# A change to a kernel

A Trainium2 kernel in Tile for eight cores. Each change is traced through the code before it is run; then its result is given, and at the end why.

## The inputs

From the reference program:

~~~python
D_MODEL = 1024
BATCH = 1
SEQ = 1024
DEPTH = 2
HEAD_DIM = 64
N_A_LAYERS = DEPTH // 2
N_B_LAYERS = DEPTH - N_A_LAYERS
MEM_LEN = 256
MEM_HEADS = 4
MEM_W = MEM_HEADS * HEAD_DIM
CONV_W = D_MODEL - MEM_W
CONV_K = 31
NSA_HEADS = (D_MODEL - MEM_W) // HEAD_DIM
NSA_W = NSA_HEADS * HEAD_DIM
NSA_KV_GROUPS = 2
HEADS_PER_GROUP = NSA_HEADS // NSA_KV_GROUPS
CMP_L = 32
CMP_STRIDE = 16
CMP_HID = 256
SEL_L = 64
N_SEL = 16
WIN = 512
Q_BLOCK = 128
D_FF = 4 * D_MODEL
KV_W = 6 * NSA_KV_GROUPS * HEAD_DIM
A_IN_W = 2 * CONV_W + MEM_W
B_IN_W = NSA_W + MEM_W + 3 * NSA_HEADS
kernel_name = 'yoco_conformer_nsa_hybrid'
~~~

The reference program's inputs, by name, type and shape, before any split over the cores:

~~~text
x: bfloat16 [1, 1024, 1024]
mem: bfloat16 [1, 256, 1024]
norm_mix_g: bfloat16 [2, 1024]
norm_mlp_g: bfloat16 [2, 1024]
mem_norm_g: bfloat16 [1024]
w_mem_kv: bfloat16 [2, 1024, 512]
mem_q_norm_g: bfloat16 [2, 64]
mem_k_norm_g: bfloat16 [2, 64]
w_out: bfloat16 [2, 1024, 1024]
w_mlp_in: bfloat16 [2, 1024, 4096]
w_mlp_out: bfloat16 [2, 4096, 1024]
a_w_in: bfloat16 [1, 1024, 1792]
a_b_glu: bfloat16 [1, 1536]
a_dw: bfloat16 [1, 31, 768]
a_dw_b: bfloat16 [1, 768]
a_ln_g: bfloat16 [1, 768]
a_ln_b: bfloat16 [1, 768]
b_w_in: bfloat16 [1, 1024, 1060]
b_gate_b: bfloat16 [1, 36]
b_q_norm_g: bfloat16 [1, 64]
kv_norm_g: bfloat16 [1024]
w_kv: bfloat16 [1024, 768]
k_norm_g: bfloat16 [3, 64]
cmp_pe_k: bfloat16 [32, 64]
cmp_pe_v: bfloat16 [32, 64]
cmp_w1_k: bfloat16 [2048, 256]
cmp_w2_k: bfloat16 [256, 64]
cmp_w1_v: bfloat16 [2048, 256]
cmp_w2_v: bfloat16 [256, 64]
~~~

## The kernel

This version passes the check below. Parts that the changes do not touch are left out, as marked.

~~~python
import numpy as np
import ml_dtypes
from concourse import mybir
import concourse.bass as bass
F32 = mybir.dt.float32
BF = mybir.dt.bfloat16
F16 = mybir.dt.float16
I32 = mybir.dt.int32
AF = mybir.ActivationFunctionType
ALU = mybir.AluOpType
AX = mybir.AxisListType
ALL = [list(range(8))]
NEG = -1.0e30
PAD = -60000.0
def input_shard_spec():
    return {}
def _tables():
    bf = ml_dtypes.bfloat16
    q = np.arange(128)
    causal = np.where(q[None, :] <= q[:, None], 0.0, NEG)
    far = np.where(q[None, :] > q[:, None], 0.0, NEG)
    n = np.arange(64)
    t = np.arange(1024)
    cm = np.where((n[None, :] * 16 + 31 <= t[:, None]) & (n[None, :] < 63), 0.0, NEG)
    cm = cm.reshape(8, 128, 64)
    cmt = np.zeros((8, 128, 128))
    cmt[:, :64, :] = cm.transpose(0, 2, 1)
    percore = np.concatenate([cm, cmt], axis=2)
    par = np.zeros((128, 2, 64))
    for p in range(2):
        par[2 * np.arange(64) + p, p, np.arange(64)] = 1.0
    static_bf = np.concatenate(
# ... lines 33 to 48 stand in the diff
    with es:
        cp = es.enter_context(tc.sbuf_pool(name="cp", bufs=1))
        wk = es.enter_context(tc.sbuf_pool(name="wk", bufs=1))
        pp = es.enter_context(tc.psum_pool(name="pp", bufs=1))
        def big(shape=(128, 2, 512), dt=F32, name="pbig"):
            return pp.tile(list(shape), dt, tag="big", bufs=2, name=name)
        def small(shape=(128, 512), dt=F32, name="psm"):
            return pp.tile(list(shape), dt, tag="sm", bufs=3, name=name)
        def outp(shape=(128, 6, 65), dt=F32, name="po"):
            return pp.tile(list(shape), dt, tag="po", bufs=1, name=name)
        def slot(shape, dt, name):
            return cp.tile(list(shape), dt, tag="r8", bufs=13, name=name)
        def ring(shape, name):
            return slot(shape, BF, name)
# ... lines 63 to 68 stand in the diff
        dma(out=xh[:], in_=x[0, bass.ds((pid * 128 + 992) % 1024, 32), :])
        gb = {}
        def load_g(name, ap):
            t = cp.tile([128, 1024], BF, tag="gb", bufs=2, name="g_" + name)
# ... lines 73 to 89 stand in the diff
        dma(out=pv_rows[18:24, :], in_=ins["a_ln_g"][0, :].rearrange("(r c) -> r c", c=128))
        dma(out=pv_rows[24:30, :], in_=ins["a_ln_b"][0, :].rearrange("(r c) -> r c", c=128))
        fl = cp.tile([128, 8], F32, name="fl")
        dma(out=fl[:], in_=d_fl[bass.ds(pid, 1), :, :].rearrange("o p f -> (o p) f"))
# ... lines 94 to 118 stand in the diff
            dma(out=w[:], in_=ins["w_mem_kv"][l, :, :].rearrange("(k p) n -> p k n", p=128))
            wmk.append(w)
        load_wmk(0)
        aw = []
        for i in range(3):
            w = slot([128, 8, 2, 256], BF, f"aw{i}")
# ... lines 125 to 131 stand in the diff
                G.tensor_copy(w[0:1, 0, 0:1], gate[0])
        def load_wout(l):
            v = ins["w_out"][l, :, :].rearrange("(k p) n -> p k n", p=128)
            us = []
            for i in range(2):
                w = ring([128, 4, 1024], f"wo{l}_{i}")
# ... lines 138 to 141 left out
        def load_mlp(l):
            vi = ins["w_mlp_in"][l, :, :].rearrange("(k p) n -> p k n", p=128)
            vo = ins["w_mlp_out"][l, :, :].rearrange("(f p) n -> p f n", p=128)
            wi, wo = [], []
# ... lines 146 to 150 left out
            for i in range(8):
                w = ring([128, 16, 256], f"wp{l}_{i}")
                touch(w)
                dma(out=w[:], in_=vo[:, (i % 2) * 16 : (i % 2 + 1) * 16, (i // 2) * 256 : (i // 2 + 1) * 256])
                wo.append(w)
            return wi, wo
        mhalf = cp.tile([128, 1], F32, name="mhalf")
# ... lines 158 to 163 stand in the diff
        def rms_rows(src, n, tag):
            p = src.shape[0]
            jk = wk.tile([128, 1024], BF, tag="junk", bufs=2, name="jk")
            ss = wk.tile([128, 1], F32, tag="ss", bufs=4, name="ss")
            S.activation(jk[0:p, 0:n], src, AF.Square, scale=float(n) ** -0.5, accum_out=ss[0:p, :])
            rs = wk.tile([128, 1], F32, tag="rs", bufs=6, name="rs")
            rsqrt(rs[0:p, :], ss[0:p, :], 1e-6)
            return rs
        def norm16(src, rs, g):
            p = src.shape[0]
            h = wk.tile([128, 1024], F16, tag="h16", bufs=2, name="h16")
            V.scalar_tensor_tensor(out=h[0:p, :], in0=src, scalar=rs[0:p, :], in1=g[0:p, :], op0=ALU.mult, op1=ALU.mult)
            return h
        def norm_split(src, rs, g):
            h32 = cp.tile([128, 1024], F32, tag="xres", bufs=2, name="h32")
            V.scalar_tensor_tensor(out=h32[:], in0=src, scalar=rs[:, :], in1=g[:, :], op0=ALU.mult, op1=ALU.mult)
# ... lines 180 to 205 stand in the diff
        h_h = norm16(xh[:], rs_h, gb["mix0"])
        hT = cp.tile([128, 8, 160], F16, tag="hTt", bufs=2, name="hT")
        hTl = cp.tile([128, 8, 128], F16, tag="hTt", bufs=2, name="hTl")
        def transpose8(h, p, evac):
            pt = small([128, 8, 128], F16, "ptr")
            for k in range(8):
                T.transpose(pt[:, k, 0:p], h[0:p, k * 128 : (k + 1) * 128], id16[0:p, 0:p])
            evac(pt)
# ... lines 214 to 218 left out
        transpose8(h_h, 32, lambda pt: V.tensor_copy(hT[:, :, 0:32], pt[:, :, 0:32]))
        pvt = small([128, 256], BF, "pvt")
        T.transpose(pvt[:, 0:30], pv_rows[:, :], idb[0:30, 0:30])
        pv = cp.tile([128, 30], F32, name="pv")
        V.tensor_copy(pv[:], pvt[:, 0:30])
# ... lines 224 to 245 stand in the diff
        pq = small([128, 256], F32, "pq")
        for k in range(8):
# ... lines 248 to 254 stand in the diff
            rs_a = rms_rows(memx[:, a, :], 1024, "mem")
            h_a, h_al = norm_split(memx[:, a, :], rs_a, gb["mem"])
            def ev_mem(pt, dst, a=a):
                V.tensor_copy(dst[:, 0:4, a * 128 : (a + 1) * 128], pt[:, 0:4, :])
                S.copy(dst[:, 4:8, a * 128 : (a + 1) * 128], pt[:, 4:8, :])
            transpose8(h_a, 128, lambda pt: ev_mem(pt, memT))
            transpose8(h_al, 128, lambda pt: ev_mem(pt, memTl))
        Kmem, Vmem = [], []
        def mem_kv(l):
# ... lines 264 to 271 stand in the diff
            for a in range(2):
                asl = slice(a * 128, (a + 1) * 128)
                pm = small([128, 512], F32, "pm")
                for k in range(8):
                    T.matmul(pm[:], memT[:, k, asl], wmk[l][:, k, :], start=(k == 0), stop=(k == 7 and not split), skip_group_check=True)
                if split:
                    for k in range(8):
                        T.matmul(pm[:, 0:256], memTl[:, k, asl], wmk[l][:, k, 0:256], start=False, stop=(k == 7), skip_group_check=True)
                S.copy(vm[:, a, :, 0:64], pm[:, 256:512].rearrange("p (h d) -> p h d", h=4))
# ... lines 281 to 287 stand in the diff
                    for h in range(4):
                        T.transpose(pk[:, h, :], kn[:, h, 0:2, :].rearrange("p a d -> p (a d)"), id16)
                        T.transpose(pl[0:64, h, :], kn[:, h, 2, :], id16)
                    V.tensor_copy(kd[:, :, asl], pk[:])
# ... lines 292 to 298 stand in the diff
                    V.tensor_copy(km[0:64, :, asl], pk[0:64, :, :])
            Kmem.append((kd, km) if split else (km,))
# ... lines 301 to 309 stand in the diff
                for h in range(n):
                    T.transpose(pt[0:64, h, :], q16[:, c0 + h, :], id16)
# ... lines 312 to 318 stand in the diff
            per = (nh + 1) // 2
            for b in range(2):
                pr = small([128, 512], F32, "pr")
                for i in range(per):
                    T.matmul(pr[64:65, i * 128 : (i + 1) * 128], nm[:, b * per + i : b * per + i + 1], id16, start=True, stop=True)
                S.copy(qa[64:65, b * per : (b + 1) * per, :].rearrange("p h q -> p (h q)"), pr[64:65, 0 : per * 128])
            return qa, per
        def weighted(nh, qa, per, tiles, k_of, v_of, mask_of, np_=128):
            po = outp()
            for kt in range(tiles):
                st = big((128, 2, 512), F32, "st")
# ... lines 330 to 335 left out
                pt = wk.tile([128, 2, 384], F16, tag="pt", bufs=3, name="pt")
# ... lines 337 to 347 left out
        def recip_sum(po, nh):
            rc = wk.tile([128, 6], F32, tag="rc", bufs=3, name="rc")
            V.tensor_scalar(out=rc[:, 0:nh], in0=po[:, 0:nh, 64], scalar1=1e-30, scalar2=None, op0=ALU.max)
            V.reciprocal(out=rc[:, 0:nh], in_=rc[:, 0:nh])
            return rc
        def mem_attention(l, qts, out3):
            pairs = list(zip(Kmem[l], qts))
# ... lines 355 to 362 stand in the diff
            pairs[-1] = (Kmem[l][-1], qa)
            po = outp()
            for kt in range(2):
# ... lines 366 to 373 stand in the diff
                    T.matmul(po[:, h, :], pt[:, h // 2, (h % 2) * 128 : (h % 2 + 1) * 128], Vmem[l][:, kt, h, :], start=(kt == 0 and h == 0), stop=(kt == 1), skip_group_check=True)
            rc = recip_sum(po, 4)
            V.tensor_tensor(out=out3, in0=po[:, 0:4, 0:64], in1=rc[:, 0:4].unsqueeze(2).to_broadcast([128, 4, 64]), op=ALU.mult)
        pqt = small([128, 4, 128], F16, "pqt0")
        for h in range(4):
# ... lines 379 to 386 stand in the diff
        ptm = small([128, 8, 128], F16, "ptm")
        for i in range(2):
            T.transpose(ptm[:, i, :], mo[:, 2 * i : 2 * i + 2, :].rearrange("p h d -> p (h d)"), id16)
        V.tensor_copy(mixT[:, 6:8, :], ptm[:, 0:2, :])
        vT = cp.tile([128, 6, 160], F16, tag="v2", name="vT")
        pcv = big((128, 2, 512), F32, "pcv")
        pcf = pcv[:].rearrange("p a b -> p (a b)")
        for b, (c0, c1) in enumerate(((0, 512), (512, 768))):
# ... lines 395 to 412 left out
        V.bn_aggr(out=mv_[:], in_=bst[:].rearrange("p a b -> p (a b)"))
# ... lines 414 to 416 left out
        V.scalar_tensor_tensor(out=nb[:], in0=mv_[:, 0:1], scalar=-1.0, in1=rl[:], op0=ALU.mult, op1=ALU.mult)
        yn = wk.tile([128, 768], F16, tag="h16", bufs=2, name="yn")
        V.tensor_scalar(out=yn[:, 0:384], in0=pcf[:, 0:384], scalar1=mv_[:, 0:1], scalar2=rl[:], op0=ALU.subtract, op1=ALU.mult)
# ... lines 420 to 430 left out
        def out_proj(mixT, wo, xin, name):
            px = big((128, 2, 512), F32, "px")
            for b in range(2):
                for k in range(8):
                    T.matmul(px[:, b, :], mixT[:, k, :], wo[k // 4][:, k % 4, b * 512 : (b + 1) * 512], start=(k == 0), stop=(k == 7))
            xo = cp.tile([128, 1024], F32, tag="xres", bufs=2, name=name)
# ... lines 437 to 447 stand in the diff
                for f in range(4):
                    for k in range(8):
                        T.matmul(ph[:, f, :], wi[u][:, k, f * 128 : (f + 1) * 128], hm[:, k, :], start=(k == 0), stop=(k == 7))
# ... lines 451 to 456 stand in the diff
                    T.matmul(px[:], hid[:, f, :], wo[2 * c + f // 16][:, f % 16, :], start=(f == 0), stop=(f == 31))
                finish(c, px)
        def ev_to(dst):
            def f(pt):
                V.tensor_copy(dst[:, 0:4, :], pt[:, 0:4, :])
                S.copy(dst[:, 4:8, :], pt[:, 4:8, :])
            return f
        mlp0 = load_mlp(0)
        x2 = cp.tile([128, 1024], F32, tag="xres", bufs=2, name="x2")
# ... lines 466 to 473 stand in the diff
        wkvB = cp.tile([128, 8, 256], BF, tag="r4", bufs=3, name="wkvB")
        wbs = [slot([128, 8, 512], BF, f"wb{i}") for i in range(2)]
        wbg = cp.tile([128, 8, 36], BF, name="wbg")
        dma(out=wkvA[:], in_=kvv[:, :, 256:768])
        dma(out=wkvB[:], in_=kvv[:, :, 0:256])
        for i in range(2):
            dma(out=wbs[i][:], in_=bwv[:, :, i * 512 : (i + 1) * 512])
        load_wmk(1)
        dma(out=wbg[:], in_=bwv[:, :, 1024:1060])
        gateb = cp.tile([128, 36], BF, name="gateb")
# ... lines 484 to 490 stand in the diff
            dma(out=w[:], in_=ins["cmp_w1_" + nm_][:, :].rearrange("(k p) n -> p k n", p=128))
            w1.append(w)
            w = cp.tile([128, 2, 64], BF, name="w2" + nm_)
            dma(out=w[:], in_=ins["cmp_w2_" + nm_][:, :].rearrange("(k p) n -> p k n", p=128))
            w2.append(w)
# ... lines 496 to 513 stand in the diff
        csend0 = wk.tile([128, 256], F16, tag="vsend", bufs=3, name="csend0")
        S.copy(csend0[:], pkv[:, 1, 0:256])
        pk = small([128, 4, 128], F16, "pk1")
# ... lines 517 to 523 stand in the diff
                T.matmul(pcs[64 * p : 64 * p + 64, i, :], csend0[:, i * 64 : (i + 1) * 64], par16[:, p * 64 : (p + 1) * 64], start=True, stop=True)
        csend = wk.tile([128, 4, 64], F16, tag="vsend", bufs=3, name="csend")
# ... lines 526 to 536 stand in the diff
        Cg = cp.tile([128, 8, 256], F16, tag="r4", bufs=3, name="Cg")
        def allgather(dst, src, pat="R p f -> S p R f", sizes=None):
            with tc.collective(replica_groups=ALL, shared_outs=[dst], sems=1) as cc:
                (r,) = cc.sems
                inc = cc.remote_dma_broadcast_einops(dst, src, remote_sem=r, repeat=pat, sizes=sizes)
                cc.wait_inc(r, inc, acquire=[dst])
        for i in range(2):
            allgather(Kgs[i][0:64, 7:15, :], ksend[:, 2 * i : 2 * i + 2, :].rearrange("p i t -> p (i t)"))
        allgather(Vg[:, 7:15, :], vsend[:])
        allgather(Cg[:], csend[:].rearrange("p i t -> p (i t)"))
# ... lines 547 to 555 stand in the diff
                T.matmul(pu[:, b, :], hqT[:, k, :], wbs[b][:, k, :], start=(k == 0), stop=(k == 7))
        pg = small([128, 36], F32, "pg")
        for k in range(8):
            T.matmul(pg[:], hqT[:, k, :], wbg[:, k, :], start=(k == 0), stop=(k == 7))
        gates = cp.tile([128, 12, 3], F32, name="gates")
        gf = gates[:].rearrange("p h b -> p (h b)")
        V.tensor_tensor(out=gf, in0=pg[:], in1=gateb[:], op=ALU.add)
# ... lines 563 to 583 stand in the diff
        G.memset(Vw[:, :, :, 64:65], 1.0)
        for g in range(2):
            V.tensor_copy(Vs[:, :, g, 0:64], Vg[:, bass.ds(dv, 8), g * 64 : (g + 1) * 64])
            V.tensor_copy(Vw[:, :, g, 0:64], Vg[:, bass.ds(dv + 3, 5), 128 + g * 64 : 128 + (g + 1) * 64])
        acc = cp.tile([128, 12, 64], F32, tag="c3", name="acc")
        def combine(po, g, br, first):
            rc = recip_sum(po, 6)
            V.tensor_tensor(out=rc[:, 0:6], in0=rc[:, 0:6], in1=gates[:, g * 6 : g * 6 + 6, br], op=ALU.mult)
            dst = acc[:, g * 6 : g * 6 + 6, :]
# ... lines 593 to 595 left out
            else:
                tmp = wk.tile([128, 6, 64], F32, tag="ctmp", bufs=1, name="ctmp")
                V.tensor_tensor(out=tmp[:], in0=po[:, :, 0:64], in1=bc, op=ALU.mult)
                G.tensor_tensor(out=dst, in0=dst, in1=tmp[:], op=ALU.add)
        def branch(br, g, nk, koff, kidx, mask, v_of, mask_of, first):
# ... lines 601 to 613 left out
            qa, per = with_max(qt1, g * 6, 6, m)
            po = weighted(6, qa, per, nk // 128, lambda kt, b: Ka[:, kidx, koff + kt * 128 : koff + (kt + 1) * 128], v_of, mask_of)
            combine(po, g, br, first)
        for g in range(2):
# ... lines 618 to 679 stand in the diff
            for h in range(6):
                T.matmul(ps[:, h, :], qt1[:, g * 6 + h, :], Kc[:, g, :], start=False, stop=(h == 5), skip_group_check=True)
            m = wk.tile([128, 6], F32, tag="m6", bufs=3, name="m6")
            V.tensor_reduce(out=m[:], in_=ps[:], axis=AX.X, op=ALU.max)
            qa, per = with_max(qt1, g * 6, 6, m)
# ... lines 685 to 689 left out
        x3 = out_proj(mixT1, wo1, x2[:], "x3")
        out_v = outs[0][0, :, :].rearrange("(r t) d -> t r d", r=8)
        def fin1(c, px):
            cs = slice(c * 256, (c + 1) * 256)
            ob = wk.tile([128, 256], BF, tag="vsend", bufs=3, name="ob")
            V.tensor_tensor(out=ob[:], in0=px[:], in1=x3[:, cs], op=ALU.add)
# ... lines 696 to 699 stand in the diff
~~~

## The check

Each version is built for the chip and then run in the instruction-level simulator with its race detector on. The run must end, and the outputs must be finite and agree with the reference within bounds. A version can fail by a data race, a semaphore race, a deadlock, NaN or inf, wrong values, a read of memory that it has not written, or a refusal by the build. The simulator fills memory that was never written with NaN and refuses most reads of bytes that still belong to an earlier tile. Tile gives a tile its slot at its first write; tiles of one tag take their slots in the order in which the code first writes them, while other ready work may be reordered; a deadlock over slots is found when the kernel is built.

## Change 1, to the kernel above

~~~diff
--- before.py
+++ after.py
@@ -33,16 +33,21 @@
         [np.eye(128), causal.T, far.T, causal, far, np.ones((128, 128))], axis=1
     ).astype(bf)
     static_h = np.concatenate([np.eye(128), np.ones((128, 128)), par.reshape(128, 128)], axis=1).astype(np.float16)
+    krows = np.zeros((8, 64, 1024), np.float16)
+    krows[:, 0, :] = 1.0
+    for c in range(8):
+        krows[c, 1, : (7 - c) * 128] = PAD
     flags = np.ones((8, 128, 8), np.float32)
     flags[0, :, 0] = 0.0
-    return static_bf, static_h, percore.astype(bf), flags
+    return static_bf, static_h, percore.astype(bf), flags, krows
 def kernel(tc, ins, outs):
     nc = tc.nc
     V, S, G, T = nc.vector, nc.scalar, nc.gpsimd, nc.tensor
-    tb_bf, tb_h, tb_pc, tb_fl = _tables()
+    tb_bf, tb_h, tb_pc, tb_fl, tb_kr = _tables()
     d_bf = nc.inline_tensor(tb_bf, name="tb_bf")
     d_h = nc.inline_tensor(tb_h, name="tb_h")
     d_pc = nc.inline_tensor(tb_pc, name="tb_pc")
+    d_kr = nc.inline_tensor(tb_kr, name="tb_kr")
     d_fl = nc.inline_tensor(tb_fl, name="tb_fl")
     import contextlib
     es = contextlib.ExitStack()
@@ -63,6 +68,11 @@
         pid = nc.sync.partition_id()
         x = ins["x"]
         dma = nc.sync.dma_start
+        dw_rows = wk.tile([31, 768], BF, tag="q16", name="dw_rows")
+        dma(out=dw_rows[:], in_=ins["a_dw"][0, :, :])
+        hb = cp.tile([128, 384], F16, name="hb")
+        dma(out=hb[:], in_=d_h[:, :])
+        id16, ones16, par16 = hb[:, 0:128], hb[:, 128:256], hb[:, 256:384]
         xm = cp.tile([128, 1024], BF, tag="xm", name="xm")
         dma(out=xm[:], in_=x[0, bass.ds(pid * 128, 128), :])
         xh = cp.tile([32, 1024], BF, tag="mixT", name="xh")
@@ -73,17 +83,12 @@
             dma(out=t[:], in_=ap.partition_broadcast(128))
             gb[name] = t
         load_g("mix0", ins["norm_mix_g"][0, :])
-        hb = cp.tile([128, 384], F16, name="hb")
-        dma(out=hb[:], in_=d_h[:, :])
-        id16, ones16, par16 = hb[:, 0:128], hb[:, 128:256], hb[:, 256:384]
         cb = cp.tile([128, 128 * 6], BF, name="cb")
         dma(out=cb[:], in_=d_bf[:, :])
         idb = cb[:, 0:128]
         causT, farT = cb[:, 128:256], cb[:, 256:384]
         caus, far = cb[:, 384:512], cb[:, 512:640]
         onesb = cb[:, 640:768]
-        dw_rows = wk.tile([31, 768], BF, tag="q16", name="dw_rows")
-        dma(out=dw_rows[:], in_=ins["a_dw"][0, :, :])
         pv_rows = cp.tile([30, 128], BF, name="pv_rows")
         dma(out=pv_rows[0:12, :], in_=ins["a_b_glu"][0, :].rearrange("(r c) -> r c", c=128))
         dma(out=pv_rows[12:18, :], in_=ins["a_dw_b"][0, :].rearrange("(r c) -> r c", c=128))
@@ -94,25 +99,21 @@
         dwb = wk.tile([1, 768], BF, tag="ctmp", bufs=1, name="dwb")
         dma(out=dwb[:], in_=ins["a_dw_b"][0:1, :])
         a_w = ins["a_w_in"][0, :, :].rearrange("(k p) n -> p k n", p=128)
+        g_rows = cp.tile([32, 128], BF, name="g_rows")
+        for i, ap in enumerate((ins["norm_mlp_g"][0, :], ins["norm_mlp_g"][1, :], ins["kv_norm_g"][:], ins["norm_mix_g"][1, :])):
+            dma(out=g_rows[8 * i : 8 * i + 8, :], in_=ap.rearrange("(r c) -> r c", c=128))
+        k_rows = cp.tile([4, 64], BF, name="k_rows")
+        dma(out=k_rows[0:3, :], in_=ins["k_norm_g"][:, :])
+        dma(out=k_rows[3:4, :], in_=ins["b_q_norm_g"][:, :])
         awq = cp.tile([128, 8, 256], BF, tag="r4", bufs=3, name="awq")
         dma(out=awq[:], in_=a_w[:, :, 1536:1792])
         memx = cp.tile([128, 2, 1024], BF, tag="r4", bufs=3, name="memx")
         dma(out=memx[:], in_=ins["mem"][0, :, :].rearrange("(a p) d -> p a d", p=128))
         load_g("mem", ins["mem_norm_g"][:])
-        gh = cp.tile([128, 9, 64], BF, name="gh")
-        for i, ap in enumerate(
-            [
-                ins["mem_q_norm_g"][0, :],
-                ins["mem_q_norm_g"][1, :],
-                ins["b_q_norm_g"][0, :],
-                ins["mem_k_norm_g"][0, :],
-                ins["mem_k_norm_g"][1, :],
-                ins["k_norm_g"][0, :],
-                ins["k_norm_g"][1, :],
-                ins["k_norm_g"][2, :],
-            ]
-        ):
-            dma(out=gh[:, i, :], in_=ap.partition_broadcast(128))
+        gh = cp.tile([128, 4, 64], BF, name="gh")
+        for i in range(2):
+            dma(out=gh[:, 2 * i, :], in_=ins["mem_q_norm_g"][i, :].partition_broadcast(128))
+            dma(out=gh[:, 2 * i + 1, :], in_=ins["mem_k_norm_g"][i, :].partition_broadcast(128))
         wmk = []
         def load_wmk(l):
             w = slot([128, 8, 512], BF, f"wmk{l}")
@@ -125,7 +126,6 @@
             for b in range(2):
                 dma(out=w[:, :, b, :], in_=a_w[:, :, b * 768 + i * 256 : b * 768 + (i + 1) * 256])
             aw.append(w)
-        load_g("mlp0", ins["norm_mlp_g"][0, :])
         gate = [None]
         def touch(w):
             if gate[0] is not None:
@@ -158,6 +158,19 @@
         V.memset(mhalf[:], -0.5)
         def rsqrt(dst, src, eps):
             p, n = src.shape
+            if n > 8:
+                ve = wk.tile([128, n], F32, tag="rq_v", name="ve")
+                V.tensor_scalar(out=ve[0:p, :], in0=src, scalar1=eps, scalar2=None, op0=ALU.add)
+                yi = wk.tile([128, n], I32, tag="rq_y", name="rq_y")
+                t = wk.tile([128, n], F32, tag="rq_t", name="rq_t")
+                V.tensor_scalar(out=yi[0:p, :], in0=ve[0:p, :].bitcast(I32), scalar1=1, scalar2=-1, op0=ALU.logical_shift_right, op1=ALU.bitwise_xor)
+                V.tensor_scalar_add_int(yi[0:p, :], yi[0:p, :], 0x5F3759E0)
+                y = yi[0:p, :].bitcast(F32)
+                for it in range(2):
+                    V.tensor_tensor(out=t[0:p, :], in0=y, in1=y, op=ALU.mult)
+                    V.scalar_tensor_tensor(out=t[0:p, :], in0=t[0:p, :], scalar=-0.5, in1=ve[0:p, :], op0=ALU.mult, op1=ALU.mult)
+                    V.scalar_tensor_tensor(out=(dst if it == 1 else y), in0=t[0:p, :], scalar=1.5, in1=y, op0=ALU.add, op1=ALU.mult)
+                return
             ve = wk.tile([128, 16], F32, tag="ve", bufs=2, name="ve")
             V.tensor_scalar(out=ve[0:p, 0:n], in0=src, scalar1=eps, scalar2=None, op0=ALU.add)
             G.tensor_tensor(out=dst, in0=ve[0:p, 0:n], in1=mhalf[0:p, :].to_broadcast([p, n]), op=ALU.pow)
@@ -180,26 +193,46 @@
             hi = wk.tile([128, 1024], F16, tag="h16", bufs=2, name="hi")
             S.copy(hi[:], h32[:])
             lo = wk.tile([128, 1024], F16, tag="junk", bufs=2, name="lo")
-            V.tensor_tensor(out=lo[:], in0=h32[:], in1=hi[:], op=ALU.subtract)
+            G.tensor_tensor(out=lo[:], in0=h32[:], in1=hi[:], op=ALU.subtract)
             return hi, lo
         def headnorm(src3, nh, gap, out3, out_lo=None):
-            sq = wk.tile([128, 8, 64], F32, tag="hsq", bufs=1, name="hsq")
-            S.activation(sq[:, 0:nh, :], src3, AF.Square, scale=0.125)
+            fold = len(src3.shape) == 4
+            view = (lambda t: t.rearrange("p (a b) d -> p a b d", a=src3.shape[1])) if fold else (lambda t: t)
+            tag, bufs = ("hsq16", 1) if nh > 4 else ("hsq", 2)
+            n_ = 16 if nh > 4 else 4
+            sq = wk.tile([128, n_, 64], F32, tag=tag, bufs=bufs, name="hsq")
+            S.activation(view(sq[:, 0:nh, :]), src3, AF.Square, scale=0.125)
             ss = wk.tile([128, 16], F32, tag="hss", bufs=2, name="hss")
             V.tensor_reduce(out=ss[:, 0:nh], in_=sq[:, 0:nh, :], axis=AX.X, op=ALU.add)
             rs = wk.tile([128, 16], F32, tag="hrs", bufs=2, name="hrs")
             rsqrt(rs[:, 0:nh], ss[:, 0:nh], 1e-6)
-            tmp = wk.tile([128, 8, 64], F32, tag="htmp", bufs=1, name="htmp")
-            V.tensor_tensor(
-                out=tmp[:, 0:nh, :], in0=src3, in1=rs[:, 0:nh].unsqueeze(2).to_broadcast([128, nh, 64]), op=ALU.mult
-            )
-            gbc = gap.unsqueeze(1).to_broadcast([128, nh, 64])
-            if out_lo is None:
-                V.tensor_tensor(out=out3, in0=tmp[:, 0:nh, :], in1=gbc, op=ALU.mult)
-            else:
-                V.tensor_tensor(out=tmp[:, 0:nh, :], in0=tmp[:, 0:nh, :], in1=gbc, op=ALU.mult)
-                V.tensor_copy(out3, tmp[:, 0:nh, :])
-                V.tensor_tensor(out=out_lo, in0=tmp[:, 0:nh, :], in1=out3, op=ALU.subtract)
+            rb = rs[:, 0:nh].unsqueeze(2).to_broadcast([128, nh, 64])
+            if gap is None and out_lo is None:
+                V.tensor_tensor(out=view(out3), in0=src3, in1=view(rb), op=ALU.mult)
+                return
+            tmp = wk.tile([128, 4, 64], F32, tag="htmp", bufs=2, name="htmp")
+            V.tensor_tensor(out=tmp[:, 0:nh, :], in0=src3, in1=rb, op=ALU.mult)
+            if gap is not None:
+                gbc = gap.unsqueeze(1).to_broadcast([128, nh, 64])
+                dst = out3 if out_lo is None else tmp[:, 0:nh, :]
+                V.tensor_tensor(out=dst, in0=tmp[:, 0:nh, :], in1=gbc, op=ALU.mult)
+            if out_lo is not None:
+                S.copy(out3, tmp[:, 0:nh, :])
+                G.tensor_tensor(out=out_lo, in0=tmp[:, 0:nh, :], in1=out3, op=ALU.subtract)
+        def norm_transposed(xin, rs, dsts):
+            xn = wk.tile([128, 1024], F16, tag="h16", bufs=2, name="xn")
+            V.tensor_scalar(out=xn[:, 0:512], in0=xin[:, 0:512], scalar1=rs[:], scalar2=None, op0=ALU.mult)
+            S.activation(xn[:, 512:1024], xin[:, 512:1024], AF.Copy, scale=rs[:])
+            pts = []
+            for b in range(2):
+                pt = small([128, 4, 128], F16, "ptn")
+                for k in range(4):
+                    T.transpose(pt[:, k, :], xn[:, (4 * b + k) * 128 : (4 * b + k + 1) * 128], id16)
+                pts.append(pt)
+            for dst, gc in dsts:
+                V.tensor_tensor(out=dst[:, 0:4, :], in0=pts[0][:], in1=gc[:, 0:4].unsqueeze(2).to_broadcast([128, 4, 128]), op=ALU.mult)
+                for k in range(4):
+                    S.activation(dst[:, 4 + k, :], pts[1][:, k, :], AF.Copy, scale=gc[:, 4 + k : 5 + k])
         rs_m = rms_rows(xm[:], 1024, "m")
         h_m, h_ml = norm_split(xm[:], rs_m, gb["mix0"])
         rs_h = rms_rows(xh[:], 1024, "h")
@@ -224,22 +257,38 @@
         dwt = small([128, 6, 32], BF, "dwt")
         for j in range(6):
             T.transpose(dwt[:, j, 0:31], dw_rows[:, j * 128 : (j + 1) * 128], idb[0:31, 0:31])
-        dwT = cp.tile([128, 6, 31], BF, name="dwT")
+        dwT = cp.tile([128, 6, 31], F32, name="dwT")
         V.tensor_scalar(out=dwT[:], in0=dwt[:, :, 0:31], scalar1=0.5, scalar2=None, op0=ALU.mult)
         bgh = cp.tile([128, 6], F32, name="bgh")
         V.tensor_scalar(out=bgh[:], in0=pv[:, 6:12], scalar1=0.5, scalar2=None, op0=ALU.mult)
         lnp = cp.tile([128, 12], F32, name="lnp")
         V.tensor_scalar(out=lnp[:], in0=pv[:, 18:30], scalar1=0.5, scalar2=None, op0=ALU.mult)
-        V.tensor_scalar(out=gh[:, 0:3, :], in0=gh[:, 0:3, :], scalar1=0.125, scalar2=None, op0=ALU.mult)
+        gm = cp.tile([128, 2, 64], F32, name="gm")
+        G.tensor_tensor(out=gm[:], in0=gh[:, 0:4:2, :], in1=gh[:, 1:4:2, :], op=ALU.mult)
+        G.tensor_scalar(out=gm[:], in0=gm[:], scalar1=0.125, scalar2=None, op0=ALU.mult)
+        pgt = small([128, 64], BF, "pgt")
+        T.transpose(pgt[:, 0:32], g_rows[0:32, :], idb[0:32, 0:32])
+        T.transpose(pgt[0:64, 32:36], k_rows[:, :], idb[0:4, 0:4])
+        gT = cp.tile([128, 4, 8], F32, name="gT")
+        V.tensor_copy(gT[:].rearrange("p a b -> p (a b)"), pgt[:, 0:32])
+        gk = cp.tile([64, 4], F32, name="gk")
+        V.tensor_copy(gk[:], pgt[0:64, 32:36])
+        V.tensor_scalar(out=gk[:, 0:3], in0=gk[:, 0:3], scalar1=gk[:, 3:4], scalar2=0.125, op0=ALU.mult, op1=ALU.mult)
         dgs = []
         for j in range(6):
             dg = ring([128, 31, 128], f"dg{j}")
-            V.tensor_tensor(
-                out=dg[:],
-                in0=idb.unsqueeze(1).to_broadcast([128, 31, 128]),
-                in1=dwT[:, j, :].unsqueeze(2).to_broadcast([128, 31, 128]),
-                op=ALU.mult,
-            )
+            if j in (2, 5):
+                for k in range(31):
+                    S.activation(dg[:, k, :], idb, AF.Copy, scale=dwT[:, j, k : k + 1])
+            else:
+                for k0 in range(0, 31, 8):
+                    n = min(8, 31 - k0)
+                    (G if j == 4 else V).tensor_tensor(
+                        out=dg[:, k0 : k0 + n, :],
+                        in0=idb.unsqueeze(1).to_broadcast([128, n, 128]),
+                        in1=dwT[:, j, k0 : k0 + n].unsqueeze(2).to_broadcast([128, n, 128]),
+                        op=ALU.mult,
+                    )
             dgs.append(dg)
         wo0 = load_wout(0)
         mixT = cp.tile([128, 8, 128], F16, tag="mixT", name="mixT0")
@@ -248,7 +297,7 @@
             T.matmul(pq[:], hT[:, k, 32:160], awq[:, k, :], start=(k == 0), stop=False)
             T.matmul(pq[:], hTl[:, k, :], awq[:, k, :], start=False, stop=(k == 7))
         qm0 = wk.tile([128, 4, 2, 64], F16, tag="qm0", name="qm0")
-        headnorm(pq[:].rearrange("p (h d) -> p h d", h=4), 4, gh[:, 0, :], qm0[:, :, 0, :], qm0[:, :, 1, :])
+        headnorm(pq[:].rearrange("p (h d) -> p h d", h=4), 4, None, qm0[:, :, 0, :], qm0[:, :, 1, :])
         memT = cp.tile([128, 8, 256], F16, tag="r4", bufs=3, name="memT")
         memTl = cp.tile([128, 8, 256], F16, tag="r4", bufs=3, name="memTl")
         for a in range(2):
@@ -264,8 +313,8 @@
             split = l == 0
             if split:
                 kd = cp.tile([128, 4, 256], F16, tag="km0", name="kd")
-            km = cp.tile([66, 4, 256], F16, tag="km", name=f"km{l}")
-            G.memset(km[64:66, :, :], 0.0)
+            km = cp.tile([128, 4, 256], F16, tag="km", name=f"km{l}")
+            G.memset(km[64:128, :, :], 0.0)
             G.memset(km[64:65, :, :], 1.0)
             vm = cp.tile([128, 2, 4, 65], F16, tag="vm", name=f"vm{l}")
             G.memset(vm[:, :, :, 64:65], 1.0)
@@ -281,7 +330,7 @@
                 src = pm[:, 0:256].rearrange("p (h d) -> p h d", h=4)
                 if split:
                     kn = wk.tile([128, 4, 3, 64], F16, tag="kn0", bufs=1, name="kn0")
-                    headnorm(src, 4, gh[:, 3, :], kn[:, :, 0, :], kn[:, :, 2, :])
+                    headnorm(src, 4, gm[:, 0, :], kn[:, :, 0, :], kn[:, :, 2, :])
                     V.tensor_copy(kn[:, :, 1, :], kn[:, :, 0, :])
                     pk = small([128, 4, 128], F16, "pk")
                     pl = small([128, 4, 128], F16, "pl")
@@ -292,7 +341,7 @@
                     S.copy(km[0:64, :, asl], pl[0:64, :, :])
                 else:
                     kn = wk.tile([128, 4, 64], F16, tag="kn", bufs=1, name="kn")
-                    headnorm(src, 4, gh[:, 4, :], kn[:])
+                    headnorm(src, 4, gm[:, 1, :], kn[:])
                     pk = small([128, 4, 128], F16, "pk")
                     for h in range(4):
                         T.transpose(pk[0:64, h, :], kn[:, h, :], id16)
@@ -301,9 +350,10 @@
             Vmem.append(vm)
         mem_kv(0)
         def q_transposed(q16, nh, name):
-            qt = cp.tile([66, nh, 128], F16, tag=name, name=name)
-            V.memset(qt[64:66, 0:nh, :], 1.0)
-            V.memset(qt[64:65, 0:nh, :], 0.0)
+            qt = cp.tile([128, nh, 128], F16, tag=name, name=name)
+            G.memset(qt[64:128, 0:nh, :], 0.0)
+            G.memset(qt[64:66, 0:nh, :], 1.0)
+            G.memset(qt[64:65, 0:nh, :], 0.0)
             for c0 in range(0, nh, 8):
                 n = min(8, nh - c0)
                 pt = small([128, 8, 128], F16, "pqt")
@@ -312,7 +362,7 @@
                 V.tensor_copy(qt[0:64, c0 : c0 + n, :], pt[0:64, 0:n, :])
             return qt
         def with_max(qt, h0, nh, m):
-            qa = wk.tile([66, 6, 128], F16, tag="qa", bufs=2, name="qa")
+            qa = wk.tile([128, 6, 128], F16, tag="qa", bufs=2, name="qa")
             G.tensor_copy(qa[:, 0:nh, :], qt[:, h0 : h0 + nh, :])
             nm = wk.tile([128, 6], F16, tag="nm", bufs=3, name="nm")
             V.tensor_scalar(out=nm[:, 0:nh], in0=m[:, 0:nh], scalar1=PAD, scalar2=-1.0, op0=ALU.max, op1=ALU.mult)
@@ -355,8 +405,7 @@
             pm = big((128, 4, 256), F32, "pms")
             for h in range(4):
                 for i, (kt_, q) in enumerate(pairs):
-                    n = 128 if i + 1 < len(pairs) else 65
-                    T.matmul(pm[:, h, :], q[0:n, h, :], kt_[0:n, h, :], start=(i == 0), stop=(i + 1 == len(pairs)))
+                    T.matmul(pm[:, h, :], q[:, h, :], kt_[:, h, :], start=(i == 0), stop=(i + 1 == len(pairs)))
             m = wk.tile([128, 6], F32, tag="m6", bufs=3, name="m6")
             V.tensor_reduce(out=m[:, 0:4], in_=pm[:], axis=AX.X, op=ALU.max)
             qa, per = with_max(qts[-1], 0, 4, m)
@@ -366,8 +415,7 @@
                 st = big((128, 2, 512), F32, "st")
                 for h in range(4):
                     for i, (kt_, q) in enumerate(pairs):
-                        n = 128 if i + 1 < len(pairs) else 65
-                        T.matmul(st[:, h // 2, (h % 2) * 128 : (h % 2 + 1) * 128], kt_[0:n, h, kt * 128 : (kt + 1) * 128], q[0:n, h, :], start=(i == 0), stop=(i + 1 == len(pairs)))
+                            T.matmul(st[:, h // 2, (h % 2) * 128 : (h % 2 + 1) * 128], kt_[:, h, kt * 128 : (kt + 1) * 128], q[:, h, :], start=(i == 0), stop=(i + 1 == len(pairs)))
                 pt = wk.tile([128, 2, 384], F16, tag="pt", bufs=3, name="pt")
                 S.activation(pt[:, :, 0:256], st[:, :, 0:256], AF.Exp)
                 for h in range(4):
@@ -379,8 +427,8 @@
             T.transpose(pqt[:, h, :], qm0[:, h, :, :].rearrange("p a d -> p (a d)"), id16)
         qt0 = cp.tile([128, 4, 128], F16, name="qt0")
         V.tensor_copy(qt0[:], pqt[:])
-        qth = cp.tile([66, 4, 128], F16, tag="qtm", name="qth")
-        V.memset(qth[64:66, :, :], 0.0)
+        qth = cp.tile([128, 4, 128], F16, tag="qtm", name="qth")
+        V.memset(qth[64:128, :, :], 0.0)
         S.copy(qth[0:64, :, :], pqt[0:64, :, :])
         mo = wk.tile([128, 4, 64], F16, tag="mo", bufs=2, name="mo")
         mem_attention(0, (qt0, qth), mo[:])
@@ -437,11 +485,10 @@
             V.tensor_tensor(out=xo[:], in0=px[:].rearrange("p a b -> p (a b)"), in1=xin, op=ALU.add)
             return xo
         x1 = out_proj(mixT, wo0, xm[:], "x1")
-        def mlp(l, xin, g, wi, wo, finish):
+        def mlp(l, xin, g, wi, wo, finish, between=None):
             rs = rms_rows(xin, 1024, "mlp")
-            h = norm16(xin, rs, g)
             hm = cp.tile([128, 8, 128], F16, tag="hTt", bufs=2, name="hm")
-            transpose8(h, 128, ev_to(hm))
+            norm_transposed(xin, rs, [(hm, g)])
             hid = cp.tile([128, 32, 128], F16, tag="hk", name=f"hid{l}")
             for u in range(8):
                 ph = small([128, 4, 128], F32, "ph")
@@ -451,6 +498,8 @@
                 r_ = wk.tile([128, 4, 128], F16, tag="relu", bufs=2, name="relu")
                 S.activation(r_[:], ph[:], AF.Relu)
                 V.tensor_tensor(out=hid[:, 4 * u : 4 * u + 4, :], in0=r_[:], in1=r_[:], op=ALU.mult)
+            if between is not None:
+                between()
             for c in range(4):
                 px = small([128, 256], F32, "pmo")
                 for f in range(32):
@@ -466,8 +515,6 @@
         def fin0(c, px):
             cs = slice(c * 256, (c + 1) * 256)
             V.tensor_tensor(out=x2[:, cs], in0=px[:], in1=x1[:, cs], op=ALU.add)
-        load_g("kv", ins["kv_norm_g"][:])
-        load_g("mix1", ins["norm_mix_g"][1, :])
         kvv = ins["w_kv"][:, :].rearrange("(k p) n -> p k n", p=128)
         bwv = ins["b_w_in"][0, :, :].rearrange("(k p) n -> p k n", p=128)
         wkvA = slot([128, 8, 512], BF, "wkvA")
@@ -484,7 +531,7 @@
         dma(out=gateb[:], in_=ins["b_gate_b"][0, :].partition_broadcast(128))
         pc_t = cp.tile([128, 192], BF, name="pc_t")
         dma(out=pc_t[:], in_=d_pc[bass.ds(pid, 1), :, :].rearrange("o p f -> (o p) f"))
-        mlp(0, x1[:], gb["mlp0"], mlp0[0], mlp0[1], fin0)
+        mlp(0, x1[:], gT[:, 0, :], mlp0[0], mlp0[1], fin0, lambda: mem_kv(1))
         w1, w2 = [], []
         for nm_ in ("k", "v"):
             w = slot([128, 16, 256], BF, "w1" + nm_)
@@ -496,18 +543,16 @@
         pe_rows = cp.tile([16, 2, 128], BF, name="pe_rows")
         for i, nm_ in enumerate(("k", "v")):
             dma(out=pe_rows[:, i, :], in_=ins["cmp_pe_" + nm_][:, :].rearrange("(a b) d -> a (b d)", b=2))
-        load_g("mlp1", ins["norm_mlp_g"][1, :])
         rs_x = rms_rows(x2[:], 1024, "x2")
-        h_kv = norm16(x2[:], rs_x, gb["kv"])
         hkT = cp.tile([128, 8, 128], F16, tag="hTt", bufs=2, name="hkT")
-        transpose8(h_kv, 128, ev_to(hkT))
+        hqT = cp.tile([128, 8, 128], F16, tag="hTt", bufs=2, name="hqT")
+        norm_transposed(x2[:], rs_x, [(hkT, gT[:, 2, :]), (hqT, gT[:, 3, :])])
         pkv = big((128, 2, 512), F32, "pkv")
         for b, (c0, c1) in enumerate(((256, 768), (0, 256))):
             for k in range(8):
                 T.matmul(pkv[:, b, 0 : c1 - c0], hkT[:, k, :], (wkvA, wkvB)[b][:, k, :], start=(k == 0), stop=(k == 7))
         kk = wk.tile([128, 4, 64], F16, tag="kk", name="kk")
-        headnorm(pkv[:, 0, 0:128].rearrange("p (h d) -> p h d", h=2), 2, gh[:, 6, :], kk[:, 0:2, :])
-        headnorm(pkv[:, 0, 256:384].rearrange("p (h d) -> p h d", h=2), 2, gh[:, 7, :], kk[:, 2:4, :])
+        headnorm(pkv[:, 0, :].rearrange("p (a b d) -> p a b d", a=2, d=64)[:, :, 0:2, :], 4, None, kk[:])
         vsend = wk.tile([128, 256], F16, tag="vsend", bufs=3, name="vsend")
         S.copy(vsend[:, 0:128], pkv[:, 0, 128:256])
         S.copy(vsend[:, 128:256], pkv[:, 0, 384:512])
@@ -517,7 +562,8 @@
         for i in range(4):
             T.transpose(pk[0:64, i, :], kk[:, i, :], id16)
         ksend = wk.tile([64, 4, 128], F16, tag="ksend", name="ksend")
-        V.tensor_copy(ksend[:], pk[0:64, :, :])
+        for i in range(2):
+            V.tensor_scalar(out=ksend[:, 2 * i : 2 * i + 2, :], in0=pk[0:64, 2 * i : 2 * i + 2, :], scalar1=gk[:, 1 + i : 2 + i], scalar2=None, op0=ALU.mult)
         pcs = small([128, 4, 64], F32, "pcs")
         for i in range(4):
             for p in range(2):
@@ -526,11 +572,8 @@
         V.tensor_copy(csend[:], pcs[:])
         Kgs = []
         for i in range(2):
-            Kg = slot([66, 15, 256], F16, "Kg")
-            G.memset(Kg[0:64, 0:7, :], 0.0)
-            G.memset(Kg[64:66, 0:7, :], PAD)
-            G.memset(Kg[64:66, 7:15, :], 0.0)
-            G.memset(Kg[64:65, :, :], 1.0)
+            Kg = slot([64, 15, 256], F16, "Kg")
+            G.memset(Kg[:, 0:7, :], 0.0)
             Kgs.append(Kg)
         Vg = slot([128, 15, 256], F16, "Vg")
         G.memset(Vg[:, 0:7, :], 0.0)
@@ -547,9 +590,6 @@
         gate[0] = Cg[0:1, 0, 0:1]
         wo1 = load_wout(1)
         mlp1 = load_mlp(1)
-        h_q = norm16(x2[:], rs_x, gb["mix1"])
-        hqT = cp.tile([128, 8, 128], F16, tag="hTt", bufs=2, name="hqT")
-        transpose8(h_q, 128, ev_to(hqT))
         pu = big((128, 2, 512), F32, "pu")
         for b in range(2):
             for k in range(8):
@@ -563,21 +603,75 @@
         S.activation(gf, gf, AF.Tanh, scale=0.5)
         V.tensor_scalar(out=gf, in0=gf, scalar1=1.0, scalar2=0.5, op0=ALU.add, op1=ALU.mult)
         u3 = pu[:].rearrange("p a (h d) -> p (a h) d", d=64)
-        q16 = wk.tile([128, 12, 64], F16, tag="q16", name="q16")
-        for c0 in (0, 6):
-            headnorm(u3[:, c0 : c0 + 6, :], 6, gh[:, 2, :], q16[:, c0 : c0 + 6, :])
-        qm1 = wk.tile([128, 4, 64], F16, tag="mo", bufs=2, name="qm1")
-        headnorm(u3[:, 12:16, :], 4, gh[:, 1, :], qm1[:])
-        mem_kv(1)
-        qtm1 = q_transposed(qm1, 4, "qtm")
+        q16 = wk.tile([128, 16, 64], F16, tag="q16", name="q16")
+        headnorm(u3, 16, None, q16[:])
+        qtm1 = q_transposed(q16[:, 12:16, :], 4, "qtm")
         qt1 = q_transposed(q16, 12, "qt1")
         mix1 = cp.tile([128, 1024], F16, tag="xm", name="mix1")
         mem_attention(1, (qtm1,), mix1[:, 768:1024].rearrange("p (h d) -> p h d", h=4))
+        ppe = small([128, 2, 16], BF, "ppe")
+        for i in range(2):
+            T.transpose(ppe[:, i, :], pe_rows[:, i, :], idb[0:16, 0:16])
+        peT = cp.tile([128, 2, 16], BF, name="peT")
+        V.tensor_copy(peT[:], ppe[:])
+        pb = small([128, 4, 2], F32, "pb")
+        for i in range(2):
+            for t in range(2):
+                for lp in range(16):
+                    T.matmul(pb[:, i * 2 + t, 0:1], w1[i][:, lp, t * 128 : (t + 1) * 128], peT[:, i, lp : lp + 1], start=(lp == 0), stop=(lp == 15))
+        hb_c = cp.tile([128, 4], F32, name="hb_c")
+        V.tensor_copy(hb_c[:], pb[:, :, 0])
+        C2 = cp.tile([128, 4, 520], F16, tag="r4", bufs=3, name="C2")
+        G.memset(C2[:, :, 512:520], 0.0)
+        for i in range(4):
+            G.tensor_copy(C2[:, i, 0:512].rearrange("p (r t) -> p r t", t=64), Cg[:, :, i * 64 : (i + 1) * 64])
+        phid = small([128, 4, 128], F32, "phid")
+        for i in range(2):
+            for t in range(2):
+                for lp in range(16):
+                    T.matmul(
+                        phid[:, i * 2 + t, :],
+                        w1[i][:, lp, t * 128 : (t + 1) * 128],
+                        C2[:, 2 * i : 2 * i + 2, lp : lp + 505 : 8],
+                        start=(lp == 0),
+                        stop=(lp == 15),
+                    )
+        uu = wk.tile([128, 4, 128], F32, tag="hsq16", bufs=1, name="uu")
+        for i in range(4):
+            V.tensor_scalar(out=uu[:, i, :], in0=phid[:, i, :], scalar1=hb_c[:, i : i + 1], scalar2=None, op0=ALU.add)
+        u2 = wk.tile([128, 4, 128], F32, tag="u2", bufs=1, name="u2")
+        G.tensor_tensor(out=u2[:], in0=uu[:], in1=uu[:], op=ALU.mult)
+        G.tensor_scalar(out=u2[:], in0=u2[:], scalar1=0.044715, scalar2=1.0, op0=ALU.mult, op1=ALU.add)
+        G.tensor_tensor(out=u2[:], in0=u2[:], in1=uu[:], op=ALU.mult)
+        S.activation(u2[:], u2[:], AF.Tanh, scale=0.7978845608028654)
+        ge = wk.tile([128, 4, 128], F16, tag="relu", bufs=2, name="ge")
+        V.scalar_tensor_tensor(out=ge[:], in0=u2[:], scalar=1.0, in1=uu[:], op0=ALU.add, op1=ALU.mult)
+        pkc = small([128, 4, 64], F32, "pkc")
+        for t in range(2):
+            T.matmul(pkc[:, 0, :], ge[:, t, :], w2[0][:, t, :], start=(t == 0), stop=(t == 1))
+        for g in range(2):
+            for t in range(2):
+                T.matmul(pkc[0:64, 1 + g, :], ge[:, 2 + t, g * 64 : (g + 1) * 64], w2[1][:, t, :], start=(t == 0), stop=(t == 1))
+        kc_raw = wk.tile([128, 1, 64], F32, tag="kc_raw", name="kc_raw")
+        V.tensor_scalar(out=kc_raw[:, 0, :], in0=pkc[:, 0, :], scalar1=0.5, scalar2=None, op0=ALU.mult)
+        kc16 = wk.tile([128, 1, 64], F16, tag="kc16", name="kc16")
+        headnorm(kc_raw[:], 1, None, kc16[:])
+        Vc = cp.tile([64, 2, 65], F16, name="Vc")
+        G.memset(Vc[:, :, 64:65], 1.0)
+        V.tensor_scalar(out=Vc[:, :, 0:64], in0=pkc[0:64, 1:3, :], scalar1=0.5, scalar2=None, op0=ALU.mult)
+        pkt = small([128, 128], F16, "pkt")
+        T.transpose(pkt[0:64, :], kc16[:, 0, :], id16)
+        Kc = cp.tile([128, 2, 64], F16, name="Kc")
+        G.memset(Kc[64:128, :, :], 0.0)
+        G.memset(Kc[64:65, :, :], 1.0)
+        V.tensor_scalar(out=Kc[0:64, :, :], in0=pkt[0:64, :].rearrange("p (g n) -> p g n", g=2), scalar1=gk[:, 0:1], scalar2=None, op0=ALU.mult)
         dv = V.partition_id()
         dg_ = G.partition_id()
-        Ka = cp.tile([66, 4, 1024], F16, tag="hk", name="Ka")
+        Ka = cp.tile([128, 4, 1024], F16, tag="hk", name="Ka")
         for i in range(4):
-            V.tensor_copy(Ka[:, i, :].rearrange("p (r t) -> p r t", t=128), Kgs[i // 2][:, bass.ds(dv, 8), (i % 2) * 128 : (i % 2 + 1) * 128])
+            dma(out=Ka[64:128, i, :], in_=d_kr[bass.ds(pid, 1), :, :].rearrange("o p f -> (o p) f"))
+        for i in range(4):
+            V.tensor_copy(Ka[0:64, i, :].rearrange("p (r t) -> p r t", t=128), Kgs[i // 2][:, bass.ds(dv, 8), (i % 2) * 128 : (i % 2 + 1) * 128])
         Vs = cp.tile([128, 8, 2, 65], F16, tag="v2", name="Vs")
         Vw = cp.tile([128, 5, 2, 65], F16, name="Vw")
         G.memset(Vs[:, :, :, 64:65], 1.0)
@@ -618,62 +712,6 @@
             branch(1, g, 1024, 0, g, ((896, caus),), lambda kt, h, g=g: Vs[:, kt, g, :], lambda kt: causT if kt == 7 else None, True)
         for g in range(2):
             branch(2, g, 640, 384, 2 + g, ((0, far), (512, caus)), lambda kt, h, g=g: Vw[:, kt, g, :], lambda kt: {0: farT, 4: causT}.get(kt), False)
-        ppe = small([128, 2, 16], BF, "ppe")
-        for i in range(2):
-            T.transpose(ppe[:, i, :], pe_rows[:, i, :], idb[0:16, 0:16])
-        peT = cp.tile([128, 2, 16], BF, name="peT")
-        V.tensor_copy(peT[:], ppe[:])
-        pb = small([128, 4, 2], F32, "pb")
-        for i in range(2):
-            for t in range(2):
-                for lp in range(16):
-                    T.matmul(pb[:, i * 2 + t, 0:1], w1[i][:, lp, t * 128 : (t + 1) * 128], peT[:, i, lp : lp + 1], start=(lp == 0), stop=(lp == 15))
-        hb_c = cp.tile([128, 4], F32, name="hb_c")
-        V.tensor_copy(hb_c[:], pb[:, :, 0])
-        C2 = cp.tile([128, 4, 520], F16, tag="r4", bufs=3, name="C2")
-        G.memset(C2[:, :, 512:520], 0.0)
-        for i in range(4):
-            G.tensor_copy(C2[:, i, 0:512].rearrange("p (r t) -> p r t", t=64), Cg[:, :, i * 64 : (i + 1) * 64])
-        phid = small([128, 4, 128], F32, "phid")
-        for i in range(2):
-            for t in range(2):
-                for lp in range(16):
-                    T.matmul(
-                        phid[:, i * 2 + t, :],
-                        w1[i][:, lp, t * 128 : (t + 1) * 128],
-                        C2[:, 2 * i : 2 * i + 2, lp : lp + 505 : 8],
-                        start=(lp == 0),
-                        stop=(lp == 15),
-                    )
-        uu = wk.tile([128, 4, 128], F32, tag="hsq", bufs=1, name="uu")
-        for i in range(4):
-            V.tensor_scalar(out=uu[:, i, :], in0=phid[:, i, :], scalar1=hb_c[:, i : i + 1], scalar2=None, op0=ALU.add)
-        u2 = wk.tile([128, 4, 128], F32, tag="htmp", bufs=1, name="u2")
-        G.tensor_tensor(out=u2[:], in0=uu[:], in1=uu[:], op=ALU.mult)
-        G.tensor_scalar(out=u2[:], in0=u2[:], scalar1=0.044715, scalar2=1.0, op0=ALU.mult, op1=ALU.add)
-        G.tensor_tensor(out=u2[:], in0=u2[:], in1=uu[:], op=ALU.mult)
-        S.activation(u2[:], u2[:], AF.Tanh, scale=0.7978845608028654)
-        ge = wk.tile([128, 4, 128], F16, tag="relu", bufs=2, name="ge")
-        V.scalar_tensor_tensor(out=ge[:], in0=u2[:], scalar=1.0, in1=uu[:], op0=ALU.add, op1=ALU.mult)
-        pkc = small([128, 4, 64], F32, "pkc")
-        for t in range(2):
-            T.matmul(pkc[:, 0, :], ge[:, t, :], w2[0][:, t, :], start=(t == 0), stop=(t == 1))
-        for g in range(2):
-            for t in range(2):
-                T.matmul(pkc[0:64, 1 + g, :], ge[:, 2 + t, g * 64 : (g + 1) * 64], w2[1][:, t, :], start=(t == 0), stop=(t == 1))
-        kc_raw = wk.tile([128, 1, 64], F32, tag="kc_raw", name="kc_raw")
-        V.tensor_scalar(out=kc_raw[:, 0, :], in0=pkc[:, 0, :], scalar1=0.5, scalar2=None, op0=ALU.mult)
-        kc16 = wk.tile([128, 1, 64], F16, tag="kc16", name="kc16")
-        headnorm(kc_raw[:], 1, gh[:, 5, :], kc16[:])
-        Vc = cp.tile([64, 2, 65], F16, name="Vc")
-        G.memset(Vc[:, :, 64:65], 1.0)
-        V.tensor_scalar(out=Vc[:, :, 0:64], in0=pkc[0:64, 1:3, :], scalar1=0.5, scalar2=None, op0=ALU.mult)
-        pkt = small([128, 128], F16, "pkt")
-        T.transpose(pkt[0:64, :], kc16[:, 0, :], id16)
-        Kc = cp.tile([66, 2, 64], F16, name="Kc")
-        V.memset(Kc[64:66, :, :], 0.0)
-        V.memset(Kc[64:65, :, :], 1.0)
-        V.tensor_copy(Kc[0:64, :, :], pkt[0:64, :].rearrange("p (g n) -> p g n", g=2))
         for g in range(2):
             ps = small([128, 6, 64], F32, "psc")
             T.matmul(ps[:], idb, pc_t[:, 0:64].unsqueeze(1).to_broadcast([128, 6, 64]), start=True, stop=False, skip_group_check=True)
@@ -696,4 +734,4 @@
             fin = cp.tile([128, 8, 256], BF, tag="r4", bufs=3, name="fin")
             allgather(fin[:], ob[:])
             dma(out=out_v[:, :, cs], in_=fin[:])
-        mlp(1, x3[:], gb["mlp1"], mlp1[0], mlp1[1], fin1)
+        mlp(1, x3[:], gT[:, 1, :], mlp1[0], mlp1[1], fin1)
~~~

### Trace

1. The diff in order.
 - `_tables`: new `krows` [8,64,1024] F16, inlined as `d_kr`.
 - `dw_rows` and `hb` are loaded earlier; `dw_rows` keeps tag `q16`.
 - New `g_rows` [32,128] and `k_rows` [4,64]; `gh` shrinks from 9 to 4 rows; five `load_g` calls go.
 - `rsqrt`: branch for n > 8 with tags `rq_v`, `rq_y`, `rq_t`.
 - `lo` moves to GpSimd; `headnorm` is rewritten with tags `hsq16`, `hsq` (bufs 2), `htmp` (bufs 2); new `norm_transposed`.
 - `dwT` becomes F32; new `gm`, `gT`, `gk`; `dg` builds are split over three engines.
 - `km`, `qt`, `qa`, `qth`, `Kc`, `Ka` grow to 128 partitions; `Kg` shrinks to 64.
 - `mem_kv(1)` runs inside `mlp(0)`; the compression block moves ahead of the branches; `uu` takes `hsq16`, `u2` its own tag.

2. Pad rows. Rows 64 to 127 of `krows` for core c hold 1.0, then `PAD` for t < (7 - c) * 128, then zeros. The former code put `PAD` on row 65 in blocks 0 to 6 and read blocks dv to dv+7. Core 0 pads 896 columns, core 3 pads 512, core 7 none, in both versions. `qt` rows 66 to 127 are zero and `Ka` rows 66 to 127 are zero, both written. `km[64:128]`, `qth[64:128]` and `Kc[64:128]` are memset before use. Every byte of the longer contraction has a writer.

3. Does the `Ka` load on the sync queue sit behind `mlp1` loads that cannot get slots? Counting tag `r8`: wmk0 1, aw 2 to 4, dg 5 to 10, wo0 11 and 12, mlp0 13 to 28, wkvA 29, wb 30 and 31, wmk1 32, w1 33 and 34, Kg 35 and 36, Vg 37, wo1 38 and 39, mlp1 40 to 55. Tile 55 needs 42 releases, which include `mlp(1)` inputs. But `touch(w)` already makes its first write on GpSimd, ahead in code of the `G.tensor_copy` in `with_max` that `x3` needs. That order can run only with ready work moving past a blocked first write, and the check's rule says that it may. The same freedom covers the `Ka` DMA.

4. `mem_kv(1)` after the eight `u` trips: wmk1 is tile 32 and needs 19 releases. Tiles 1 to 12 are finished, and wi0 to wi6 are used in trips 0 to 6, so the 19 are reached. `memT` is still held in `r4`: awq, memx and memT fill three slots, memTl follows awq, wkvB follows memx, and Cg takes a released one. No cycle appears.

5. Gains. `gT` row order is mlp0, mlp1, kv, mix1, and the uses are indices 0, 1, 2, 3 of that list. `gk` columns 0 to 2 are `k_norm_g` times `b_q_norm_g` times 0.125; `ksend` pair i takes column 1 + i, the compressed keys column 0. Moving a query gain onto the key leaves each dot product unchanged. `gm` pairs row 2i with 2i+1. These agree.

6. `rsqrt` at n = 16: `~(i >> 1) + 0x5F3759E0` equals `0x5F3759DF - (i >> 1)`. If the add rounds in fp32, as the Trainium skill's vector page describes for that ALU, the seed moves by about 64 units of the bit pattern, which two Newton steps absorb. GpSimd operands in the new `lo`, `out_lo`, `gm` and `dg` lines all lie in SBUF.

7. Space. Is there room for the extra scratch? Former `hsq` and `htmp` took 2048 each, 4096 bytes. Now `hsq16` is 16 * 64 * 4 = 4096, `hsq` 2 * 1024, `htmp` 2 * 1024, `u2` 2048: 10240. That is 6144 more, so the totals need adding, per partition.
 - `cp`, large: r8 13 * 8192 = 106496; r4 3 * 4160 = 12480 (C2 is the largest); hk 8192; xres 8192; hTt 2 * 2560 = 5120; gb 4096; xm 2048; mixT 2048; km0 2048; km 2048; qt1 3072; acc 3072. Sum 158912.
 - `cp`, rest: cb 1536, hb 768, v2 2080, Vw 1300, vm 1040, qtm 1024, qt0 1024, dwT 744, wbg 576, gm 512, gh 512, w2 512, pe_rows 512, pc_t 384, pv_rows 256, g_rows 256, Vc 260, Kc 256, and the small ones (gates 144, k_rows 128, gT 128, pv 120, gateb 72, peT 64, lnp 48, fl 32, bgh 24, gk 16, hb_c 16, mhalf 4) 796. Sum 14348.
 - `wk`: junk 4096, h16 4096, pt 4608, qa 3072, the four above 10240, q16 2048, relu 2048, ctmp 1536, kn0 1536, vsend 1536, qm0 1024, mo 1024, ksend 1024, kn 512, kk 512, kc_raw 256, kc16 128, rq 192, ve 128, hss 128, hrs 128, and rc, m6, nm, ss, rs 220. Sum 40092.

8. Together: 158912 + 14348 + 40092 = 213352 bytes. The Trainium skill's SBUF page gives 224 KiB active less a 16 KiB descriptor carveout, about 208 KiB, which is 212992. The printed tiles alone pass it by 360 bytes. The convolution and layer-norm scratch (`bst`, `mv_`, `rl`, `nb`) stands in omitted lines and padding of small tiles only adds.

9. Does the count fit the version that passes? Subtract 6144, then q16 512, dwT 372, gm 512, the four new gain tiles 528, rq 192, and add back 640 for `gh`: 205732. That leaves about 7 KiB for unseen tiles, so the former kernel fits and the new one does not. Both pools are opened by `es.enter_context` and live to the end, so neither lends room to the other.

10. The arithmetic, masks and slot order close. The added scratch carries the two pools beyond the usable partition, a fault independent of any schedule and met while building. The margin is narrow and the limit is stated as approximate, which leaves some chance of a pass. The forecast is a refusal for lack of space.

Verdict before the run: the build refuses it (chance of passing: 24 in 100).

### Result

The version was refused by the build.

~~~text
ValueError: Not enough space for pool "wk" with 45.40625 kb per partition, max_allocated=0 in MemoryType.SB. There was 38.4375 kb per partition left
Pool allocated at kernel.py:56
~~~

## Trying a fix

Steps 7 and 8 found this fault. The message gives pool "wk" a need of 45.40625 kb with 38.4375 kb left, so 7136 bytes are missing; the 6144 added under `hsq16`, `hsq`, `htmp` and `u2` are the largest part of the growth.

~~~diff
--- before.py
+++ after.py
@@ -199,7 +199,7 @@
             fold = len(src3.shape) == 4
             view = (lambda t: t.rearrange("p (a b) d -> p a b d", a=src3.shape[1])) if fold else (lambda t: t)
-            tag, bufs = ("hsq16", 1) if nh > 4 else ("hsq", 2)
+            tag, bufs = ("xres", 2) if nh > 4 else ("hsq", 1)
             n_ = 16 if nh > 4 else 4
-            sq = wk.tile([128, n_, 64], F32, tag=tag, bufs=bufs, name="hsq")
+            sq = (cp if nh > 4 else wk).tile([128, n_, 64], F32, tag=tag, bufs=bufs, name="hsq")
             S.activation(view(sq[:, 0:nh, :]), src3, AF.Square, scale=0.125)
             ss = wk.tile([128, 16], F32, tag="hss", bufs=2, name="hss")
@@ -211,5 +211,5 @@
                 V.tensor_tensor(out=view(out3), in0=src3, in1=view(rb), op=ALU.mult)
                 return
-            tmp = wk.tile([128, 4, 64], F32, tag="htmp", bufs=2, name="htmp")
+            tmp = wk.tile([128, 4, 64], F32, tag="htmp", bufs=1, name="htmp")
             V.tensor_tensor(out=tmp[:, 0:nh, :], in0=src3, in1=rb, op=ALU.mult)
             if gap is not None:
@@ -637,14 +637,14 @@
                         stop=(lp == 15),
                     )
-        uu = wk.tile([128, 4, 128], F32, tag="hsq16", bufs=1, name="uu")
+        uv = cp.tile([128, 8, 128], F32, tag="xres", bufs=2, name="uv")
+        uu, u2 = uv[:, 0:4, :], uv[:, 4:8, :]
         for i in range(4):
             V.tensor_scalar(out=uu[:, i, :], in0=phid[:, i, :], scalar1=hb_c[:, i : i + 1], scalar2=None, op0=ALU.add)
-        u2 = wk.tile([128, 4, 128], F32, tag="u2", bufs=1, name="u2")
-        G.tensor_tensor(out=u2[:], in0=uu[:], in1=uu[:], op=ALU.mult)
-        G.tensor_scalar(out=u2[:], in0=u2[:], scalar1=0.044715, scalar2=1.0, op0=ALU.mult, op1=ALU.add)
-        G.tensor_tensor(out=u2[:], in0=u2[:], in1=uu[:], op=ALU.mult)
-        S.activation(u2[:], u2[:], AF.Tanh, scale=0.7978845608028654)
+        G.tensor_tensor(out=u2, in0=uu, in1=uu, op=ALU.mult)
+        G.tensor_scalar(out=u2, in0=u2, scalar1=0.044715, scalar2=1.0, op0=ALU.mult, op1=ALU.add)
+        G.tensor_tensor(out=u2, in0=u2, in1=uu, op=ALU.mult)
+        S.activation(u2, u2, AF.Tanh, scale=0.7978845608028654)
         ge = wk.tile([128, 4, 128], F16, tag="relu", bufs=2, name="ge")
-        V.scalar_tensor_tensor(out=ge[:], in0=u2[:], scalar=1.0, in1=uu[:], op0=ALU.add, op1=ALU.mult)
+        V.scalar_tensor_tensor(out=ge[:], in0=u2, scalar=1.0, in1=uu, op0=ALU.add, op1=ALU.mult)
         pkc = small([128, 4, 64], F32, "pkc")
         for t in range(2):
~~~

The patch frees 4096 bytes of `hsq16`, 2048 of `u2` and 1024 each of `hsq` and `htmp`: 8192 against 7136 missing, leaving 1056. The borrowed `xres` slot is 4096 bytes already. Its order becomes x1, x2, the 16-head squares, `uv`, x3; x2 keeps one slot while the others follow x1, so no cycle arises. What remains is a hidden fault, most likely slots around the `Ka` DMA, or the integer `rsqrt`. Chance of passing: 66 in 100.

The patched version passed the check.

The run confirms that with 8192 bytes freed the build finds room, and that the slot order with `xres` holds; the patched version was not run on a chip. The patch cures the fault for the check. It gives up the second buffers of `hsq` and `htmp`, though dropping one of them would do (7168 bytes, 32 over). The two `gb` slots, unused after the memory norms, were another place for scratch.

## Why change 1 failed

The rule is that every tag at its largest tile times its `bufs`, summed over both live pools, must fit one partition. It comes from the build's message; the Trainium skill's SBUF page gives about 208 KiB usable.

Step 7 has the 6144 bytes. The rest of the growth in `wk` is 512 for `q16` and 192 for the three `rq_` tags, 6848 in all. In `cp`, F32 `dwT`, `gm` and the gain tiles, less the smaller `gh`, add 772. Together that is 7620 bytes. By that count, only 484 spare bytes protected the former kernel.

On a chip. The build refuses this version, so no program exists and nothing reaches a chip.

The trace in hindsight. The forecast was right. Steps 7 and 8 decided it: the printed tiles sum to 213352 bytes, 360 over 212992.
- Step 1, "five `load_g` calls go": four go (`mlp0`, `kv`, `mix1`, `mlp1`).
- Step 2, "Rows 64 to 127 of `krows`": `krows` has 64 rows per core; its rows 0 to 63 land in rows 64 to 127 of `Ka`.

The real shortfall is larger than 360 because `wk` needs 6404 bytes more than the 40092 counted; small-tile padding and left-out lines likely hold the rest. If the ceiling is 208 KiB, `cp` took 173632, against 173260 counted. Step 10's doubt whether the build would refuse is settled, though the message does not print the limit itself. The patched version passed with the `r8` and `r4` tiles of steps 3 and 4 unchanged, which bears out that no cycle forms there.

To carry over. When a change adds tags or buffers, or enlarges the largest tile of a tag, in pools that together nearly fill SBUF, total every tag at its largest tile times `bufs` across all live pools, and treat left-out tiles as further load.
